# A change to a kernel

A Trainium2 kernel in raw Bass. Each change is traced through the code before it is run; then its result is given, and at the end why.

## The inputs

From the reference program:

~~~python
D_MODEL = 1024
BATCH = 1
SEQ = 512
DEPTH = 2
DEC_BATCH = 1
DEC_SEQ = 64
PAST_LEN = 256
CHUNK = 64
N_A = DEPTH // 2
N_B = DEPTH - N_A
POOL_WINDOWS = (2, 4, 8, 16)
POOL_GROUPS = len(POOL_WINDOWS)
POOL_WIDTH = D_MODEL // 2
POOL_GROUP_DIM = POOL_WIDTH // POOL_GROUPS
POOL_HIST = max(POOL_WINDOWS) - 1
FOX_HEAD_DIM = 64
FOX_WIDTH = D_MODEL // 2
FOX_HEADS = FOX_WIDTH // FOX_HEAD_DIM
MEM_TOKENS = 256
MEM_HEADS = 4
MEM_WIDTH = D_MODEL // 2
MEM_HEAD_DIM = MEM_WIDTH // MEM_HEADS
MIX_WIDTH = POOL_WIDTH + MEM_WIDTH
D_FF = ((8 * D_MODEL // 3 + 255) // 256) * 256
Q_BLOCK = 128
EPS = 1e-6
FORGET_BIAS_INIT = 3.0
FOX_SCALE = FOX_HEAD_DIM ** -0.5
MEM_SCALE = MEM_HEAD_DIM ** -0.5
kernel_name = 'yoco_pool_fox_stream_step'
_drawn_inputs = setup_inputs
def setup_inputs(seed: int = 0) -> dict:
    key = jax.random.key(seed)
    ks = iter(jax.random.split(key, 40))
    D = D_MODEL
    def nrm(shape, scale=1.0):
        return scale * jax.random.normal(next(ks), shape, jnp.float32)
    def gain(shape):
        return 1.0 + nrm(shape, 0.05)
    inp = {}
    inp['x_prompt'] = nrm((BATCH, SEQ, D))
    inp['x_sample'] = nrm((DEC_BATCH, DEC_SEQ, D))
    inp['state_pool'] = nrm((N_A, DEC_BATCH, POOL_HIST, POOL_WIDTH))
    inp['cache_fox_k'] = nrm((DEC_BATCH, PAST_LEN, FOX_HEADS, FOX_HEAD_DIM))
    inp['cache_fox_v'] = nrm((DEC_BATCH, PAST_LEN, FOX_HEADS, FOX_HEAD_DIM))
    inp['cache_fox_logf'] = jax.nn.log_sigmoid(FORGET_BIAS_INIT + nrm((DEC_BATCH, PAST_LEN, FOX_HEADS)))
    inp['cache_mem_k'] = nrm((DEPTH, DEC_BATCH, MEM_TOKENS, MEM_HEADS, MEM_HEAD_DIM))
    inp['cache_mem_v'] = nrm((DEPTH, DEC_BATCH, MEM_TOKENS, MEM_HEADS, MEM_HEAD_DIM))
    inp['mem_prompt'] = nrm((BATCH, MEM_TOKENS, D))
    inp['g_mix'] = gain((DEPTH, D))
    inp['w_in'] = nrm((DEPTH, D, MIX_WIDTH), D ** -0.5)
    inp['w_out'] = nrm((DEPTH, MIX_WIDTH, D), MIX_WIDTH ** -0.5)
    inp['q_norm_mem'] = gain((DEPTH, MEM_HEAD_DIM))
    inp['g_mem'] = gain((DEPTH, D))
    inp['w_mem_kv'] = nrm((DEPTH, D, 2 * MEM_WIDTH), D ** -0.5)
    inp['k_norm_mem'] = gain((DEPTH, MEM_HEAD_DIM))
    inp['w_pool'] = nrm((N_A, POOL_GROUPS, POOL_GROUP_DIM, POOL_GROUP_DIM), POOL_GROUP_DIM ** -0.5)
    inp['pool_scale'] = 1.0 + nrm((N_A, POOL_WIDTH), 0.1)
    inp['q_norm_fox'] = gain((N_B, FOX_HEAD_DIM))
    inp['g_kv'] = gain((D,))
    inp['w_kv'] = nrm((D, 2 * FOX_WIDTH + FOX_HEADS), D ** -0.5)
    inp['k_norm_fox'] = gain((FOX_HEAD_DIM,))
    inp['b_f'] = FORGET_BIAS_INIT + nrm((FOX_HEADS,), 0.1)
    inp['g_ffn'] = gain((DEPTH, D))
    inp['w_gu'] = nrm((DEPTH, D, 2 * D_FF), D ** -0.5)
    inp['w_down'] = nrm((DEPTH, D_FF, D), D_FF ** -0.5)
    return inp
def setup_inputs(seed=0):
    import zlib
    import numpy as np
    out = dict(_drawn_inputs(seed))
    spreads = {}
    factors = {'cache_fox_logf': 7.337, 'q_norm_mem': 8.0, 'q_norm_fox': 7.929}
    for name, (base, spread) in spreads.items():
        noise = np.random.default_rng([zlib.crc32(name.encode()), seed]).standard_normal(out[name].shape)
        drawn = base * np.exp(spread * noise) if base else spread * noise
        out[name] = __import__('jax').numpy.asarray(drawn.astype(out[name].dtype))
    for name, factor in factors.items():
        out[name] = (out[name] * factor).astype(out[name].dtype)
    return out
~~~

## The kernel

This version passes the check below. Parts that the changes do not touch are left out, as marked.

~~~python
from contextlib import ExitStack
import numpy as np
import concourse.bass as bass
from concourse import mybir
F32 = mybir.dt.float32
F32R = mybir.dt.float32r
BF16 = mybir.dt.bfloat16
ACT = mybir.ActivationFunctionType
ALU = mybir.AluOpType
AX = mybir.AxisListType
P = 128
EPS = 1e-6
WINDOWS = (2, 4, 8, 16)
NEG = -1.0e38
RAW_SLOTS = 4
SPLIT_SLOTS = 2
def at(base, per=0, i=0):
    if isinstance(i, int) or per == 0:
        return base + (per * i if per else 0)
    return i * per + base
class Step:
    def __init__(self, kind=None, p=None, g=None, view=None, ncol=None, moving=None, evac=None, c=None,
# ... lines 23 to 26 left out
        self.kind = kind
# ... lines 28 to 38 left out
        self.buf = buf
        self.width = width
# ... lines 41 to 43 left out
        self.block = block
# ... lines 45 to 66 left out
        self.last = last
# ... lines 68 to 70 left out
def encoder_kernel(nc, ins, outs):
    x_prompt, x_sample = ins["x_prompt"], ins["x_sample"]
    D = x_prompt.shape[2]
    L = x_prompt.shape[1]
    LS = x_sample.shape[1]
    T = L + LS
    KC = D // P
    DEPTH = ins["w_in"].shape[0]
    FF = ins["w_down"].shape[1]
    FC = FF // P
    MT_TOK = ins["mem_prompt"].shape[1]
    MK = MT_TOK // P
    HIST = ins["state_pool"].shape[2]
    PAST = ins["cache_fox_k"].shape[1]
    PK = PAST // P
    FH = ins["cache_fox_k"].shape[2]
    FD = ins["cache_fox_k"].shape[3]
    W2 = D // 2
    HC = W2 // P
    HALF = T // 2
    TT = L // P
    NT = TT + 1
    assert L % P == 0 and LS == 64 and DEPTH == 2 and HC == 4 and FD == 64 and FC % 2 == 0
    assert TT == 4 and MK == 2 and PK == 2 and HALF <= 512
    SUB = [(FC + 3 - s) // 4 for s in range(4)]
    SUB0 = [sum(SUB[:s]) for s in range(4)]
    assert sum(SUB) == FC and max(SUB) <= KC
    steps = []
    count = {"panel": 0, "acc": 0, "job": 0, "sq": 0, "xs": 0, "ys": 0, "unit": 0, "normed": 0, "store": 0,
             "zero": 0, "win": 0, "r": 0, "h": 0, "rm": 0, "msq": 0, "pool": 0, "bank": 0}
    panel_shape = []
    units_before, sq_of_norm, branch_bank = {}, {}, {}
    def take(what, n=1):
        count[what] += n
        if what == "job":
            for m in range(count["job"] - n, count["job"]):
                units_before[m] = count["unit"]
        return count[what] - n
    def add(kind, **f):
        s = Step(kind=kind, **f)
        steps.append(s)
        return s
    def panel(view, nk, ncol=P):
        p = take("panel")
        panel_shape.append((nk, ncol))
        return p
    def group(view, ncol, moving, evac, **f):
        p = panel(view, KC, ncol)
        g = take("acc")
        add("group", p=p, g=g, view=view, ncol=ncol, moving=moving, **f)
        add("evac", p=p, g=g, evac=evac, **f)
        return g
    def square(buf, c, g, width):
        return add("square", s=take("sq"), buf=buf, c=c, g=g, width=width).s
    def norm(s, buf, c, gain, width, block):
        n = add("norm", s=s, m=take("job"), n=take("normed"), buf=buf, c=c, gain=gain,
                width=width, block=block, layer=layer).n
        sq_of_norm[n] = s
        return n
    def turn(name, **f):
        return add("turn", name=name, m=take("job"), **f).m
    def store(name, **f):
        return add("store", name=name, o=take("store"), **f).o
    def resid(layer, which, nsub, pbase):
        f = dict(units=count["unit"], layer=layer, which=which, nsub=nsub, p=pbase, g=take("acc", KC), o=count["store"],
                 final=layer == DEPTH - 1 and which == "down", body=4 if nsub == 1 else 2)
        if f["final"]:
            f.update(m=take("job", KC))
        else:
            f.update(xs=take("xs", KC), s=take("sq", KC), z=take("zero"), rjob=rjob[0])
        add("resid", **f)
    rjob = [0]
    marks = {}
    def colsof(w, n0, n1):
        return lambda: w[:, :, n0:n1]
# ... lines 146 to 153 left out
        def chunk(kind, tiles, c, pairs):
            bank = take("bank")
            for n, pair in enumerate(pairs):
                units = []
                for h, t in pair:
                    keys = MT_TOK if kind == "mem" else (P * (t + 1) if t < TT else PAST + LS)
                    per = 1 if kind == "mem" else 2
                    units.append(Step(kind="unit", att=kind, u=take("unit"), h=h, t=t, c=h // per, e=h % per, per=per,
                                      nq=P if t < TT else LS, nk=keys, layer=layer, j=bank))
                twos.append(Step(kind="two", rows=units, first=not twos, last=n == len(pairs) - 1, layer=layer,
                                 j=bank, c=c, t=tiles, att=kind))
            return bank
        for kind, heads in branches:
# ... lines 167 to 175 left out
        before = dict(jobs=count["job"], s=count["sq"], g=count["acc"])
# ... lines 177 to 197 left out
        def spread(n):
            for _ in range(min(n, len(fill))):
                fill.pop(0)()
        def normed_head(kind, c, g, width, then=None):
            def squares(turn_):
                s = square(kind, c, g, width)
                norms.append(lambda: norm(s, kind, c, kind, width, kind in ("fq", "fk")))
                if then is not None:
                    thens.append(then)
            return squares
# ... lines 208 to 234 left out
        def mem_split(c):
            return lambda: add("mem_split", layer=layer, c=c, s=take("msq"), jobs=marks["memt", layer])
# ... lines 237 to 250 left out
                    def windows(turn_):
                        pn = take("pool")
                        add("windows", c=c, n=pn, g=count["acc"], o=take("win", c + 4))
                        def product_(turn_):
                            add("pool", c=c, m=take("job"), y=take("ys"), n=pn)
                        pend.append((turn_ + 1, product_, "pool"))
# ... lines 257 to 276 left out
            def make(c=c, kind=kind):
                g = group(colsof(w_mem[layer], c * P, (c + 1) * P), P, "m", kind, c=c % HC,
                          first=c == 0, xs=layer * KC, layer=layer)
                if kind == "mk":
                    pend.append((now + 1, normed_head("mk", c, g, MT_TOK,
                                                      lambda n_: lambda turn_: turn("mk", c=c, n=n_, layer=layer)), "sq"))
                else:
                    pend.append((now + 1, lambda turn_: turn("mv", c=c % HC, g=g, layer=layer), "turn"))
# ... lines 285 to 304 left out
                    def stored(n_):
                        def turned(turn_):
                            m = turn("fk", c=c, n=n_)
                            store("fk", c=c, m=m)
                        return turned
# ... lines 310 to 314 left out
                        def gates(turn_):
                            turn("gate", g=g)
                            add("log_sigmoid", m=count["job"])
                            store("logf")
                            turn("cfk")
                            turn("cmk", layer=layer)
                            pend.append((turn_ + 2, lambda t_: add("cumsum", m=take("job")), "cumsum"))
# ... lines 322 to 347 left out
    NPANEL = count["panel"]
    GATE_STEPS = 8
    F_STEPS = 7
    DVE_CONSTS = 6 + sum(w - 1 for w in WINDOWS)
    base = 16640
    ctx = ExitStack()
    with ctx:
        def place(name, shape, dt, offset):
            return nc.alloc_sbuf_tensor_at(name, shape, dt, offset=offset)
        XB = KC * T * 4
# ... lines 358 to 365 left out
        X = place("X", [P, KC, T], F32, o_x)
        XH = place("XH", [P, KC, T], F32R, o_xh)
        XL = place("XL", [P, KC, T], F32R, o_xh + XB)
        HH = place("HH", [P, FC, T], F32R, o_hh)
        HL = place("HL", [P, FC, T], F32R, o_hl)
        RAW = place("RAW", [P, RAW_SLOTS, KC, P], F32, o_raw)
        WH = place("WH", [P, SPLIT_SLOTS, KC, P], F32R, o_wh)
        WL = place("WL", [P, SPLIT_SLOTS, KC, P], F32R, o_wl)
        top = [o_e]
        def small(name, shape, dt):
            size = 2 if dt == BF16 else 4
            for n in shape[1:]:
                size *= n
            size = (size + 31) // 32 * 32
            t = place(name, shape, dt, top[0])
            top[0] += size
            assert top[0] <= 229344, name
            return t
        R = small("R", [P, T], F32)
        RM = small("RM", [P, MT_TOK], F32)
        SQ = small("SQ", [P, 2, T], F32)
        ACC = small("ACC", [P, T], F32)
        TG = small("TG", [P, T], F32)
        TU = small("TU", [P, T], F32)
        TGU = [TG, TU]
        MSQ = [slice(0, MT_TOK), slice(MT_TOK, 2 * MT_TOK)]
        IDENT = small("IDENT", [P, P], F32)
        ONES = small("ONES", [P, P], F32)
        BLK = small("BLK", [P, P], F32)
        IDB = small("IDB", [P, P], BF16)
        MASK = small("MASK", [P, P], BF16)
        NVEC = 8 * 7 + 4 + HC + 2
        VROW = small("VROW", [NVEC, P], F32)
        VEC = small("VEC", [P, NVEC], F32)
        GQ = small("GQ", [P, 4], F32)
        BF = small("BF", [FH, 1], F32)
        EPSC = small("EPSC", [P, 2], F32)
        INVC = small("INVC", [P, HC, 16], F32)
        STAT = small("STAT", [P, 3, 4], F32)
        FP = small("FP", [96, L + PAST + LS], BF16)
        NFP = small("NFP", [96, L + PAST + LS], BF16)
        CL = small("CL", [P, PK, FH], F32)
        G_MIX, G_FFN, G_KV, G_MEM = 0, 16, 32, 40
        QN_M, KN_M, PSC, QN_F, KN_F = 56, 58, 60, 64, 65
        a0 = o_hh + XB
        b0 = o_hl + XB
        c0 = o_xh
        MB = KC * MT_TOK * 4
        MH = place("MH", [P, KC, MT_TOK], F32R, a0)
        ML = place("ML", [P, KC, MT_TOK], F32R, b0)
        MTR = place("MTR", [P, KC, MT_TOK], F32, a0 + MB)
        MRAW = place("MRAW", [P, MK, D], F32, b0 + MB)
        UW = HIST + L + HIST + LS
        U = place("U", [P, HC, UW], F32, a0 + 2 * MB)
        FQ = place("FQ", [P, HC, T], F32, a0 + 2 * MB)
        o_l3 = a0 + 2 * MB + HC * UW * 4
        L3 = place("L3", [P, NT + PK, 96], F32, o_l3)
        WP = place("WP", [P, HC, P], F32, o_l3)
        TRI = place("TRI", [P, L], F32, o_l3 + (NT + PK) * 96 * 4)
        assert o_l3 + (NT + PK) * 96 * 4 + L * 4 <= o_hl
        ZQ = place("ZQ", [P, HC, T], F32, b0 + 2 * MB)
        o_cfv = b0 + 2 * MB + HC * T * 4
        CFV = place("CFV", [P, PK, W2], F32, o_cfv)
        HRAW = place("HRAW", [HIST, W2], F32, o_cfv)
        SEL = place("SEL", [96, FH, P], BF16, o_cfv + PK * W2 * 4)
        assert o_cfv + PK * W2 * 4 + FH * P * 2 <= o_raw
        PR = place("PR", [P, 6, 512], F32, a0)
        FT = place("FT", [96, L + PAST + LS], F32, a0)
        PT = place("PT", [P, 4, 512], F32, b0)
        STG = [place("STG0", [P, NT, P], F32, b0 + MB + 4096), place("STG1", [P, NT, P], F32, a0 + MB + 4096)]
        CMK = place("CMK", [P, MK, W2], F32, a0 + MB)
        CFK = place("CFK", [P, PK, W2], F32, a0 + MB + 4096)
        PST = place("PST", [HIST, 2, W2], F32, a0 + MB + 4096)
        CMV = place("CMV", [P, MK, W2], F32, b0 + MB)
        XR = place("XR", [P, TT, D], F32, o_hh)
        XRS = place("XRS", [LS, D], F32, o_hl)
        FK = place("FK", [P, HC, T], F32, c0)
        PW = place("PW", [P, 2, UW], F32, o_hl + XB // 2)
        o_vt = c0 + HC * T * 4
        VT = place("VT", [P, NT, W2], F32, o_vt)
        MKTOK = place("MKTOK", [P, MK, W2], F32, o_vt)
        PD = place("PD", [P, 2, T], F32, o_hh + XB // 2)
        o_c1 = o_vt + NT * W2 * 4
        CFKT = place("CFKT", [P, HC, PAST], F32, o_c1)
        MKT = place("MKT", [P, HC, MT_TOK], F32, o_c1 + 4096)
        MV = place("MV", [P, MK, W2], F32, o_c1 + 8192)
        CMKT = place("CMKT", [P, HC, MT_TOK], F32, o_c1 + 12288)
        YST = [place(f"YST{k}", [P, NT, P], F32, c0 + k * NT * P * 4) for k in range(2)]
        assert o_c1 + 16384 <= o_hh
        LG = small("LG", [P, 6, NT, FH], F32)
        ACCP = ctx.enter_context(nc.psum_tensor("ACCP", [P, 2, 2, 512], F32))
        MISC = ctx.enter_context(nc.psum_tensor("MISC", [P, 2, 2, 512], F32))
        def sem(name):
            return ctx.enter_context(nc.semaphore(name))
        raw_loaded = [sem(f"raw_loaded{i}") for i in range(RAW_SLOTS)]
        hi_ready, lo_ready = sem("hi_ready"), sem("lo_ready")
        panel_used, acc_free = sem("panel_used"), sem("acc_free")
        misc_done, misc_free = sem("misc_done"), sem("misc_free")
        sq_ready, sq_free = sem("sq_ready"), sem("sq_free")
        msq_ready, msq_free = sem("msq_ready"), sem("msq_free")
        half_taken = sem("half_taken")
        xh_ready, xl_ready = sem("xh_ready"), sem("xl_ready")
        yh_ready, yl_ready = sem("yh_ready"), sem("yl_ready")
        mh_ready, ml_ready = sem("mh_ready"), sem("ml_ready")
        r_ready, rm_ready = sem("r_ready"), sem("rm_ready")
        ln_done = sem("ln_done")
# ... lines 472 to 484 left out
        consts, consts_dve = sem("consts"), sem("consts_dve")
# ... lines 486 to 493 left out
        block = ctx.enter_context(nc.Block())
        def halves(w):
            return [(0, w)] if w <= 512 and w != T else [(0, HALF), (HALF, T)]
        def moving_of(kind):
            return {"x": (XH, XL, xl_ready, T), "y": (HH, HL, yl_ready, T),
                    "m": (MH, ML, ml_ready, MT_TOK)}[kind]
        def scores_bank(r):
            return MISC[0:r.nq, (r.u // 2) % 2, r.u % 2]
        def turned_bank(r, g):
            return ACCP[:, g % 2, r.u % 2]
        def values_bank(j, layer):
            return ACCP[:, (attend_g[layer] + 1) % 2, j % 2]
        attend_g = {s.two.layer: s.g for s in steps if s.kind == "scores"}
        BUF = {"q": ZQ, "fq": FQ, "mk": MKT, "fk": FK}
        def r_scale(act, a, m, r):
            for k, (lo, hi) in enumerate(halves(T)):
                a.activation(R[:, lo:hi], MISC[:, m % 2, k, 0:hi - lo], ACT.Ln, bias=EPSC[:, 0:1], scale=1.0 / D)\
                    .then_inc(misc_free if k else ln_done, 1)
            act.wait_ge(misc_free, m + 1)
            a.activation(R[:], R[:], ACT.Exp, scale=-0.5).then_inc(r_ready, 1)
# ... lines 514 to 564 left out
        def pool(s, dve, v):
            dve.wait_ge(yh_ready, s.y + 1)
            dve.wait_ge(misc_free, s.m + 1)
            v.tensor_tensor(HL[:, s.c], PD[:, s.n % 2], HH[:, s.c], ALU.subtract).then_inc(yl_pooled, 1)
        def scale_probs(two, dve, v):
            u, nq = two.rows[0].u, two.rows[0].nq
            dve.wait_ge(probs_ready, u + 2)
            v.reciprocal(STAT[0:nq, 2, u % 4:u % 4 + 2], STAT[0:nq, 1, u % 4:u % 4 + 2]).then_inc(recip_ready, 1)
            dve.wait_ge(recip_ready, u // 2 + 1)
            for r in two.rows:
                pr = PR[0:nq, r.u % 6, 0:r.nk]
                v.tensor_scalar(pr, pr, STAT[0:nq, 2, r.u % 4:r.u % 4 + 1], None, ALU.mult).then_inc(probs_normed, 1)
        VECTORS = [(G_MIX, G_MIX + 16, ins["g_mix"].rearrange("l (k p) -> (l k) p", p=P)),
# ... lines 578 to 583 left out
        def _(sp):
            def load(p, src, per=0, i=0):
                nk, ncol = panel_shape[p]
                src = src if not callable(src) else src()
                if p >= RAW_SLOTS:
                    sp.wait_ge(lo_ready, at(p - RAW_SLOTS + 1, per, i))
                sp.dma_start(RAW[:, p % RAW_SLOTS, 0:nk, 0:ncol], src).then_inc(raw_loaded[p % RAW_SLOTS], 16)
            for tt in range(TT):
                sp.dma_start(XR[:, tt], x_prompt[0, tt * P:(tt + 1) * P]).then_inc(xin_loaded[tt], 16)
                if tt == 0:
                    sp.dma_start(XRS[:], x_sample[0]).then_inc(xin_loaded[TT], 16)
            for n0, n1, src in VECTORS[4:]:
                sp.dma_start(VROW[n0:n1], src).then_inc(vec_loaded, 16)
            for e in range(2):
                sp.dma_start(VROW[QN_F:QN_F + 1, e * FD:(e + 1) * FD], ins["q_norm_fox"]).then_inc(vec_loaded, 16)
                sp.dma_start(VROW[KN_F:KN_F + 1, e * FD:(e + 1) * FD], ins["k_norm_fox"].rearrange("(a d) -> a d", a=1)).then_inc(vec_loaded, 16)
            load(0, next(s for s in steps if s.p == 0 and s.kind == "group").view)
            sp.wait_ge(xin_loaded[TT - 1], 16)
            for s in steps:
                if s.kind == "group":
                    if s.p:
                        load(s.p, s.view)
                elif s.kind == "resid" and s.which == "out":
                    with sp.Fori(0, KC // 4) as i:
                        cols = [sp.snap(i * (4 * P) + k * P) for k in range(4)]
                        for k in range(4):
                            load(s.p + k, w_out[s.layer][:, :, bass.ds(cols[k], P)], 4, i)
                elif s.kind == "resid":
                    with sp.Fori(0, KC) as i:
                        col = sp.snap(i * P)
                        for k in range(4):
                            load(s.p + k, w_down[s.layer][:, SUB0[k]:SUB0[k] + SUB[k], bass.ds(col, P)], 4, i)
                    if s.final:
                        sp.wait_ge(misc_free, s.m + KC)
                        sp.dma_start(outs["y_prompt"][0].rearrange("(t p) d -> p t d", p=P)[:, :, D - P:D],
                                     YST[1][:, 0:TT]).then_inc(y_last_stored, 16)
                elif s.kind == "up":
                    with sp.Fori(0, FC // 2) as i:
                        cols = [sp.snap(i * (2 * P) + (k // 2) * P + (k % 2) * FF) for k in range(4)]
                        for k in range(4):
                            load(s.p + k, w_gu[s.layer][:, :, bass.ds(cols[k], P)], 4, i)
# ... lines 625 to 641 left out
            def out(dst, src, stored):
                gp.dma_start(dst, src).then_inc(stored, 16)
# ... lines 644 to 708 left out
        def _(act):
# ... lines 710 to 712 left out
            def split_hi(q, per=0, i=0):
                if q >= NPANEL:
                    return
                nk, ncol = panel_shape[q]
                act.wait_ge(raw_loaded[q % RAW_SLOTS], at(16 * (q // RAW_SLOTS + 1), 4 * per, i))
                if q >= SPLIT_SLOTS:
                    act.wait_ge(panel_used, at(q - SPLIT_SLOTS + 1, per, i))
                a.activation(WH[:, q % SPLIT_SLOTS, 0:nk, 0:ncol], RAW[:, q % RAW_SLOTS, 0:nk, 0:ncol],
                             ACT.Copy).then_inc(hi_ready, 1)
            a.preload_act_table_set("natural_log_exp_and_others")
            for s in steps:
# ... lines 724 to 727 left out
                elif s.kind == "turn":
# ... lines 729 to 742 left out
                    elif s.name == "hist":
                        src = ps[:, 0, 0:HC * 16].rearrange("p (k t) -> p k t", t=16)[:, :, 0:HIST]
                        a.activation(U[:, :, HIST + L:2 * HIST + L], src, ACT.Copy).then_inc(misc_free, 1)
                    elif s.name == "mk":
                        a.activation(MKTOK[:, :, s.c * P:(s.c + 1) * P],
                                     ps[:, 0, 0:MT_TOK].rearrange("p (t c) -> p t c", c=P), ACT.Copy).then_inc(misc_free, 1)
                    elif s.name == "mv":
                        a.activation(MV[:, :, s.c * P:(s.c + 1) * P],
                                     ps[:, 0, 0:MT_TOK].rearrange("p (t c) -> p t c", c=P), ACT.Copy).then_inc(misc_free, 1)
                    elif s.name in ("cmk", "cfk"):
                        dst = CMKT if s.name == "cmk" else CFKT
# ... lines 754 to 767 left out
                    elif s.name == "gate":
                        act.wait_ge(consts_dve, DVE_CONSTS)
                        a.activation(LG[:, 1, 0:TT], ps[:, 0, 0:TT * FH].rearrange("p (t h) -> p t h", h=FH), ACT.Copy).then_inc(ln_done, 1)
                        a.activation(LG[0:LS, 1, TT], ps[0:LS, 0, TT * FH:NT * FH], ACT.Copy).then_inc(misc_free, 1)
                elif s.kind == "square":
# ... lines 773 to 775 left out
                    else:
                        act.wait_ge(misc_free, NT + 1)
                        src = X[:, s.c]
                    if s.s >= 2:
                        act.wait_ge(sq_free, s.s - 1)
                    a.activation(SQ[:, s.s % 2, 0:s.width], src, ACT.Square).then_inc(sq_ready, 1)
                elif s.kind == "split_x0":
                    act.wait_ge(misc_free, NT + 1)
                    a.activation(XH[:, s.c], X[:, s.c], ACT.Copy, scale=VEC[:, G_MIX + s.c:G_MIX + s.c + 1]).then_inc(xh_ready, 1)
                elif s.kind == "split_kv":
                    a.activation(HH[:, s.c], X[:, s.c], ACT.Copy, scale=VEC[:, G_KV + s.c:G_KV + s.c + 1]).then_inc(yh_ready, 1)
                elif s.kind == "mem_split":
                    act.wait_ge(misc_free, s.jobs)
                    if s.s >= 2:
                        act.wait_ge(msq_free, s.s - 1)
                    a.activation(TU[:, MSQ[s.s % 2]], MTR[:, s.c], ACT.Square).then_inc(msq_ready, 1)
                    v = G_MEM + KC * s.layer + s.c
                    a.activation(MH[:, s.c], MTR[:, s.c], ACT.Copy, scale=VEC[:, v:v + 1]).then_inc(mh_ready, 1)
                elif s.kind in ("r", "rm"):
                    act.wait_ge(misc_done, s.m + 1)
                    if s.kind == "r":
                        r_scale(act, a, s.m, s.r)
                    else:
                        a.activation(RM[:], MISC[:, s.m % 2, 0, 0:MT_TOK], ACT.Ln, bias=EPSC[:, 0:1], scale=1.0 / D).then_inc(misc_free, 1)
                        act.wait_ge(misc_free, s.m + 1)
                        a.activation(RM[:], RM[:], ACT.Exp, scale=-0.5).then_inc(rm_ready, 1)
                elif s.kind == "norm":
                    act.wait_ge(misc_done, s.m + 1)
                    n = FD if s.block else P
                    hv = halves(s.width)
# ... lines 806 to 808 left out
                    act.wait_ge(misc_free, s.m + 1)
                    a.activation(SQ[:, s.s % 2, 0:s.width], SQ[:, s.s % 2, 0:s.width], ACT.Exp, scale=-0.5).then_inc(inv_ready, 1)
                elif s.kind == "pool":
                    act.wait_ge(misc_done, s.m + 1)
                    scale = VEC[:, PSC + s.c:PSC + s.c + 1]
                    for k, (lo, hi) in enumerate(halves(T)):
                        a.activation(HH[:, s.c, lo:hi], MISC[:, s.m % 2, k, 0:hi - lo], ACT.Copy, scale=scale).then_inc(yh_ready if k else ln_done, 1)
                    for k, (lo, hi) in enumerate(halves(T)):
                        a.activation(PD[:, s.n % 2, lo:hi], MISC[:, s.m % 2, k, 0:hi - lo], ACT.Copy, scale=scale).then_inc(misc_free if k else ln_done, 1)
                elif s.kind == "log_sigmoid":
                    act.wait_ge(gate_steps, 1)
# ... lines 820 to 865 left out
                    def take_y(k, turn_, i, s=s):
                        act.wait_ge(misc_done, at(s.m + turn_ + 1, s.body, i))
                        if turn_ >= 0:
                            if not isinstance(i, int) or i or turn_ > 1:
                                act.wait_ge(y_stored[k], at(32 * (turn_ // 2), 32, i))
                        elif not isinstance(i, int) or i > 1:
                            act.wait_ge(y_stored[k], at(-32, 32, i))
                        ps = MISC[:, (s.m + turn_) % 2]
                        a.activation(YST[k][:, 0:TT], ps[:, 0].rearrange("p (t c) -> p t c", c=P), ACT.Copy).then_inc(ln_done, 1)
                        a.activation(YST[k][0:LS, TT], ps[0:LS, 1, 0:P], ACT.Copy).then_inc(misc_free, 1)
# ... lines 876 to 904 left out
                elif s.kind == "up":
                    def up_body(i, first, last, s=s):
                        for k in range(4):
                            if last:
                                split_hi(s.p + 4 * i + k + 2)
                            else:
                                split_hi(s.p + k + 2, 4, i)
                            if first and k == 0:
                                act.wait_ge(misc_done, s.m + 1)
                                r_scale(act, a, s.m, s.r)
                                a.preload_act_table_set("silu_and_others")
                            j = i * 2 + k // 2
                            if k % 2 == 0:
                                act.wait_ge(acc_free, at(s.g + k + 1, 4, i))
                                a.activation(TG[:], TG[:], ACT.Silu).then_inc(silu_done, 1)
                            else:
                                act.wait_ge(h_ready, at(s.j + k // 2 + 1, 2, i))
                                a.activation(HH[:, j], TU[:], ACT.Copy).then_inc(hh_ready, 1)
                    up_body(0, True, False)
                    with act.Fori(1, FC // 2 - 1) as i:
                        up_body(i, False, False)
                    up_body(FC // 2 - 1, False, True)
                    a.preload_act_table_set("natural_log_exp_and_others")
        @block.vector
        def _(dve):
            v = nc.vector
            v.memset(ONES[:], 1.0).then_inc(consts_dve, 1)
            v.memset(BLK[:], 0.0).then_inc(consts_dve, 1)
            v.memset(EPSC[:], EPS).then_inc(consts_dve, 1)
            v.memset(LG[:], 0.0).then_inc(consts_dve, 1)
            dve.wait_ge(consts_dve, 2)
            v.memset(BLK[0:FD, 0:FD], 1.0).then_inc(consts_dve, 1)
            v.memset(BLK[FD:P, FD:P], 1.0).then_inc(consts_dve, 1)
            for gi, w in enumerate(WINDOWS):
                for t in range(w - 1):
                    v.memset(INVC[:, gi, t:t + 1], 1.0 / (t + 1)).then_inc(consts_dve, 1)
            v.memset(U[:, :, 0:HIST], 0.0).then_inc(pads_ready, 1)
            def split_lo(q, per=0, i=0):
                if q >= NPANEL:
                    return
                nk, ncol = panel_shape[q]
                dve.wait_ge(hi_ready, at(q + 1, per, i))
                v.tensor_tensor(WL[:, q % SPLIT_SLOTS, 0:nk, 0:ncol], RAW[:, q % RAW_SLOTS, 0:nk, 0:ncol],
                                WH[:, q % SPLIT_SLOTS, 0:nk, 0:ncol], ALU.subtract).then_inc(lo_ready, 1)
            def split_lo_x(dst, x, gain, hi):
                return v.scalar_tensor_tensor(dst, x, gain, hi, ALU.mult, ALU.subtract)
            def sum_squares(q, width, first, acc, per=0, i=0):
                dve.wait_ge(sq_ready, at(q + 1, per, i))
                if first:
                    return v.tensor_copy(acc, SQ[:, q % 2, 0:width]).then_inc(sq_free, 1)
                dve.wait_ge(sq_free, at(q, per, i))
                return v.tensor_tensor(acc, acc, SQ[:, q % 2, 0:width], ALU.add).then_inc(sq_free, 1)
            for s in steps:
                if s.kind == "first_panel":
                    split_lo(s.p)
                elif s.kind == "group":
                    split_lo(s.p + 2)
                elif s.kind == "square" and s.g is None:
                    sum_squares(s.s, T, s.c == 0, ACC[:])
                elif s.kind == "split_x0":
                    dve.wait_ge(xh_ready, s.xs + 1)
                    split_lo_x(XL[:, s.c], X[:, s.c], VEC[:, G_MIX + s.c:G_MIX + s.c + 1], XH[:, s.c]).then_inc(xl_ready, 1)
                elif s.kind == "split_kv":
                    dve.wait_ge(yh_ready, s.ys + 1)
                    split_lo_x(HL[:, s.c], X[:, s.c], VEC[:, G_KV + s.c:G_KV + s.c + 1], HH[:, s.c]).then_inc(yl_ready, 1)
                elif s.kind == "mem_split":
                    dve.wait_ge(msq_ready, s.s + 1)
                    if s.c == 0:
                        v.tensor_copy(TG[:, 0:MT_TOK], TU[:, MSQ[s.s % 2]]).then_inc(msq_free, 1)
                    else:
                        dve.wait_ge(msq_free, s.s)
                        v.tensor_tensor(TG[:, 0:MT_TOK], TG[:, 0:MT_TOK], TU[:, MSQ[s.s % 2]], ALU.add).then_inc(msq_free, 1)
                    dve.wait_ge(mh_ready, KC * s.layer + s.c + 1)
                    vv = G_MEM + KC * s.layer + s.c
                    split_lo_x(ML[:, s.c], MTR[:, s.c], VEC[:, vv:vv + 1], MH[:, s.c]).then_inc(ml_ready, 1)
                elif s.kind == "norm":
# ... lines 981 to 984 left out
                    if s.n == 0:
                        dve.wait_ge(gate_act, 2)
                    v.scalar_tensor_tensor(b, b, gain, SQ[:, s.s % 2, 0:s.width], ALU.mult, ALU.mult).then_inc(sq_free, 1)
                elif s.kind == "evac":
                    evac(s, dve, v)
# ... lines 990 to 993 left out
                elif s.kind == "log_sigmoid":
# ... lines 995 to 997 left out
                    dve.wait_ge(gate_act, 3)
                    v.tensor_scalar(LG[:, 4], LG[:, 3], 1.0, None, ALU.add).then_inc(gate_steps, 1)
                    dve.wait_ge(gate_steps, 2)
                    v.scalar_tensor_tensor(LG[:, 3], LG[:, 4], -1.0, LG[:, 3], ALU.add, ALU.subtract).then_inc(gate_steps, 1)
                    v.reciprocal(LG[:, 2], LG[:, 4]).then_inc(gate_steps, 1)
                    dve.wait_ge(gate_steps, 4)
# ... lines 1004 to 1018 left out
                    def link(ins):
                        n[0] += 1
                        ins.then_inc(f_steps, 1)
                        dve.wait_ge(f_steps, n[0])
# ... lines 1023 to 1081 left out
                elif s.kind == "up":
                    def up_body(i, first, last, s=s):
                        for k in range(4):
                            if last:
                                split_lo(s.p + 4 * i + k + 2)
                            else:
                                split_lo(s.p + k + 2, 4, i)
                            if first and k == 0:
                                dve.wait_ge(r_ready, s.r + 1)
                            j = i * 2 + k // 2
                            dve.wait_ge(panel_used, at(s.p + k + 1, 4, i))
                            dst = TG if k % 2 == 0 else TU
                            for hf, (lo, hi) in enumerate(halves(T)):
                                v.tensor_tensor(dst[:, lo:hi], ACCP[:, (s.g + k) % 2, hf, 0:hi - lo], R[:, lo:hi],
                                                ALU.mult).then_inc(acc_free if hf else half_taken, 1)
                            if k % 2:
                                dve.wait_ge(acc_free, at(s.g + k + 1, 4, i))
                                dve.wait_ge(silu_done, at(s.j + k // 2 + 1, 2, i))
                                v.tensor_tensor(TU[:], TG[:], TU[:], ALU.mult).then_inc(h_ready, 1)
                                dve.wait_ge(hh_ready, at(s.j + k // 2 + 1, 2, i))
                                v.tensor_tensor(HL[:, j], TU[:], HH[:, j], ALU.subtract).then_inc(hl_ready, 1)
                    up_body(0, True, False)
                    with dve.Fori(1, FC // 2 - 1) as i:
# ... lines 1105 to 1107 left out
        def _(pe):
            t = nc.tensor
            def product(p, g, nk, ncol, hi, lo, width, k0, first, last, per=0, i=0, ready=None, r=None, order=None):
                pe.wait_ge(lo_ready, at(p + 1, per, i))
                q = p % SPLIT_SLOTS
# ... lines 1113 to 1125 left out
            def misc_ready(m, per=0, i=0):
                if m >= 2 or per:
                    pe.wait_ge(misc_free, at(m - 1, per, i))
                if units_before.get(m, 0):
                    pe.wait_ge(probs_ready, units_before[m])
                    pe.wait_ge(pt_ready, units_before[m])
            def turn_blocks(m, blocks):
                for k, (dst, src, n) in enumerate(blocks):
                    last = t.transpose(dst, src, IDENT[0:n, 0:n])
                last.then_inc(misc_done, 1)
            def sums(m, mat, src, width):
                hv = halves(width)
                for k, (lo, hi) in enumerate(hv):
                    last = t.matmul(MISC[:, m % 2, k, 0:hi - lo], mat[:], src[:, lo:hi], start=True, stop=True)
                last.then_inc(misc_done, 1)
            def sum_of_squares(s):
                misc_ready(s.m)
                pe.wait_ge(sq_free, s.s)
                sums(s.m, ONES, ACC, T)
            pe.wait_ge(consts, 6)
            pe.wait_ge(consts_dve, DVE_CONSTS)
            for s in steps:
                if s.kind == "group":
                    hi, lo, sem_, width = moving_of(s.moving)
                    if s.g >= 2:
# ... lines 1151 to 1153 left out
                elif s.kind == "turn":
# ... lines 1155 to 1170 left out
                    elif s.name == "mk":
                        pe.wait_ge(sq_free, sq_of_norm[s.n] + 1)
                        turn_blocks(s.m, [(ps[:, 0, k * P:(k + 1) * P], MKT[:, s.c, k * P:(k + 1) * P], P) for k in range(MK)])
                    elif s.name == "mv":
# ... lines 1175 to 1190 left out
                    elif s.name in ("fk", "fv"):
                        if s.name == "fk":
                            pe.wait_ge(sq_free, sq_of_norm[s.n] + 1)
                            src = FK[:, s.c]
                        else:
# ... lines 1196 to 1202 left out
                                    + [(ps[0:LS, 0, TT * FH:NT * FH], TG[0:FH, L:T], FH)])
                elif s.kind == "r" and s.layer:
                    sum_of_squares(s)
                elif s.kind == "rm":
                    misc_ready(s.m)
                    pe.wait_ge(ml_ready, KC * (s.r + 1))
                    sums(s.m, ONES, TG, MT_TOK)
                elif s.kind == "norm":
                    misc_ready(s.m)
                    pe.wait_ge(sq_ready, s.s + 1)
                    sums(s.m, BLK if s.block else ONES, SQ[:, s.s % 2], s.width)
                elif s.kind == "pool":
                    pe.wait_ge(pooled_in, s.n + 1)
                    pe.wait_ge(wp_loaded, 16)
                    misc_ready(s.m)
                    sums(s.m, WP[:, s.c], PD[:, s.n % 2], T)
                elif s.kind == "cumsum":
# ... lines 1220 to 1225 left out
                    for k in range(PK):
                        t.matmul(MISC[0:96, s.m % 2, 1, k * P:n], L3[:, NT + k], TRI[:, 0:n - k * P], start=k == 0, stop=False)
                    t.matmul(MISC[0:96, s.m % 2, 1, PAST:n], L3[0:LS, TT], TRI[0:LS, 0:LS], start=False, stop=True).then_inc(misc_done, 1)
                elif s.kind == "scores":
                    two = s.two
# ... lines 1231 to 1237 left out
                    if two.att == "mem":
                        for r in two.rows:
                            kt = MKT if r.t < TT else CMKT
                            t.matmul(scores_bank(r)[:, 0:r.nk], ZQ[:, r.h, r.t * P:r.t * P + r.nq], kt[:, r.h],
                                     start=True, stop=True).then_inc(scores_ready, 1)
                    else:
                        for part in range(2 if two.t == TT else 1):
# ... lines 1245 to 1254 left out
                        for r in two.rows:
                            S = scores_bank(r)
# ... lines 1257 to 1276 left out
                    def tiles_of(r):
                        if r.att == "mem":
                            vt = MV if r.t < TT else CMV
                            return [(vt[:, k, r.h * P:(r.h + 1) * P], P) for k in range(MK)]
                        cols = slice(r.h * FD, (r.h + 1) * FD)
                        if r.t < TT:
                            return [(VT[:, k, cols], P) for k in range(r.t + 1)]
                        return [(CFV[:, k, cols], P) for k in range(PK)] + [(VT[0:LS, TT, cols], LS)]
                    def value(r, k, n_tiles):
                        rows = slice(0, P) if r.att == "mem" else slice(r.e * FD, (r.e + 1) * FD)
                        vk, n = tiles_of(r)[k]
                        c0_ = r.t * P if r.t < TT else r.c * LS
                        return t.matmul(values_bank(two.j, two.layer)[rows, c0_:c0_ + r.nq], vk,
                                        PT[0:n, r.u % 4, k * P:k * P + r.nq], start=k == 0, stop=k == n_tiles - 1)
# ... lines 1291 to 1308 left out
                    def y_turn(k, turn_, i, s=s):
                        m = s.m + turn_
                        misc_ready(m, s.body, i)
                        pe.wait_ge(acc_free, at(s.g + turn_ + 1, s.body, i))
                        ps = MISC[:, m % 2]
                        turn_blocks(m, [(ps[:, 0, b * P:(b + 1) * P], TGU[k][:, b * P:(b + 1) * P], P) for b in range(TT)]
                                    + [(ps[0:LS, 1, 0:P], TGU[k][:, L:T], P)])
# ... lines 1316 to 1335 left out
                elif s.kind == "up":
                    def up_body(i, first, s=s):
                        for k in range(4):
                            pe.wait_ge(acc_free, at(s.g + k - 1, 4, i))
                            product(s.p + k, s.g + k, KC, P, XH, XL, T, 0, True, True, 4, i,
                                    [(xl_ready, s.xs + c + 1) for c in range(KC)] if first and k == 0 else None)
                            if first and k == 0:
                                misc_ready(s.m)
                                pe.wait_ge(sq_free, s.s)
                                sums(s.m, ONES, ACC, T)
                    up_body(0, True)
                    with pe.Fori(1, FC // 2) as i:
                        up_body(i, False)
_INS = ["x_prompt", "x_sample", "state_pool", "cache_fox_k", "cache_fox_v", "cache_fox_logf", "cache_mem_k",
        "cache_mem_v", "mem_prompt", "g_mix", "w_in", "w_out", "q_norm_mem", "g_mem", "w_mem_kv", "k_norm_mem",
        "w_pool", "pool_scale", "q_norm_fox", "g_kv", "w_kv", "k_norm_fox", "b_f", "g_ffn", "w_gu", "w_down"]
def kernel(**inputs):
    import concourse.bacc as bacc
    from concourse.bass_utils import run_bass_kernel_spmd
    B, L, D = inputs["x_prompt"].shape
    DB, LS, _ = inputs["x_sample"].shape
    NA, _, HIST, PW = inputs["state_pool"].shape
    _, _, FH, FD = inputs["cache_fox_k"].shape
    DEPTH, _, M, MHEADS, MD = inputs["cache_mem_k"].shape
# ... lines 1360 to 1368 left out
    for name in _INS:
        a = np.ascontiguousarray(inputs[name])
        arrays[f"in_{name}"] = a
        ins[name] = nc.dram_tensor(f"in_{name}", a.shape, mybir.dt.from_np(a.dtype), kind="ExternalInput").ap()
    outs = {name: nc.dram_tensor(f"out_{name}", shape, F32, kind="ExternalOutput").ap() for name, shape in shapes.items()}
# ... lines 1374 to 1377 left out
~~~

## The check

Each version is built for the chip and then run in the instruction-level simulator with its race detector on. The run must end, and the outputs must be finite and agree with the reference within bounds. A version can fail by a data race, a semaphore race, a deadlock, NaN or inf, wrong values, a read of memory that it has not written, or a refusal by the build. The simulator fills memory that was never written with NaN and refuses most reads of bytes that still belong to an earlier tile. The race detector takes semaphore waits and drains, with what follows from them, as order. Queue order serves between TensorE's matmuls and transposes, except in the row-tile case below; on another engine it does not order a compute instruction's write after an earlier compute instruction's read, whatever the distance. It also counts as data races, when nothing orders them, two engines on one PSUM bank and 32-partition quadrant, reads included; two matmuls from different row tiles of one tiling mode into one bank and quadrant; and two Pool instructions in which different Q7 cores both read or both write the same 16 partitions, the cores being counted from each operand's start partition. A wait on an engine's compute instruction covers its earlier compute instructions. Most reads of SBUF or PSUM bytes last written under another tensor's name are refused, padding included.

## Change 1, to the kernel above

~~~diff
--- before.py
+++ after.py
@@ -97,9 +97,9 @@
     assert sum(SUB) == FC and max(SUB) <= KC
     steps = []
     count = {"panel": 0, "acc": 0, "job": 0, "sq": 0, "xs": 0, "ys": 0, "unit": 0, "normed": 0, "store": 0,
-             "zero": 0, "win": 0, "r": 0, "h": 0, "rm": 0, "msq": 0, "pool": 0, "bank": 0}
+             "zero": 0, "win": 0, "r": 0, "h": 0, "rm": 0, "msq": 0, "pool": 0, "bank": 0, "split_sq": 0}
     panel_shape = []
-    units_before, sq_of_norm, branch_bank = {}, {}, {}
+    units_before, sq_of_norm, job_of_norm, branch_bank = {}, {}, {}, {}
     def take(what, n=1):
         count[what] += n
         if what == "job":
@@ -121,11 +121,12 @@
         add("evac", p=p, g=g, evac=evac, **f)
         return g
     def square(buf, c, g, width):
-        return add("square", s=take("sq"), buf=buf, c=c, g=g, width=width).s
+        return add("square", s=take("sq"), n=None if g is None else take("split_sq"), buf=buf, c=c, g=g, width=width).s
     def norm(s, buf, c, gain, width, block):
         n = add("norm", s=s, m=take("job"), n=take("normed"), buf=buf, c=c, gain=gain,
                 width=width, block=block, layer=layer).n
         sq_of_norm[n] = s
+        job_of_norm[n] = count["job"] - 1
         return n
     def turn(name, **f):
         return add("turn", name=name, m=take("job"), **f).m
@@ -383,15 +384,17 @@
             return t
         R = small("R", [P, T], F32)
         RM = small("RM", [P, MT_TOK], F32)
+        SQL = place("SQL", [P, 2, T], F32R, top[0])
         SQ = small("SQ", [P, 2, T], F32)
+        SQH = small("SQH", [P, T], F32R)
         ACC = small("ACC", [P, T], F32)
         TG = small("TG", [P, T], F32)
         TU = small("TU", [P, T], F32)
         TGU = [TG, TU]
         MSQ = [slice(0, MT_TOK), slice(MT_TOK, 2 * MT_TOK)]
         IDENT = small("IDENT", [P, P], F32)
-        ONES = small("ONES", [P, P], F32)
-        BLK = small("BLK", [P, P], F32)
+        ONES = small("ONES", [P, P], F32R)
+        BLK = small("BLK", [P, P], F32R)
         IDB = small("IDB", [P, P], BF16)
         MASK = small("MASK", [P, P], BF16)
         NVEC = 8 * 7 + 4 + HC + 2
@@ -402,7 +405,6 @@
         EPSC = small("EPSC", [P, 2], F32)
         INVC = small("INVC", [P, HC, 16], F32)
         STAT = small("STAT", [P, 3, 4], F32)
-        FP = small("FP", [96, L + PAST + LS], BF16)
         NFP = small("NFP", [96, L + PAST + LS], BF16)
         CL = small("CL", [P, PK, FH], F32)
         G_MIX, G_FFN, G_KV, G_MEM = 0, 16, 32, 40
@@ -421,6 +423,7 @@
         o_l3 = a0 + 2 * MB + HC * UW * 4
         L3 = place("L3", [P, NT + PK, 96], F32, o_l3)
         WP = place("WP", [P, HC, P], F32, o_l3)
+        FP = place("FP", [96, L + PAST + LS], BF16, o_l3)
         TRI = place("TRI", [P, L], F32, o_l3 + (NT + PK) * 96 * 4)
         assert o_l3 + (NT + PK) * 96 * 4 + L * 4 <= o_hl
         ZQ = place("ZQ", [P, HC, T], F32, b0 + 2 * MB)
@@ -462,6 +465,7 @@
         panel_used, acc_free = sem("panel_used"), sem("acc_free")
         misc_done, misc_free = sem("misc_done"), sem("misc_free")
         sq_ready, sq_free = sem("sq_ready"), sem("sq_free")
+        sqh_ready, sql_ready = sem("sqh_ready"), sem("sql_ready")
         msq_ready, msq_free = sem("msq_ready"), sem("msq_free")
         half_taken = sem("half_taken")
         xh_ready, xl_ready = sem("xh_ready"), sem("xl_ready")
@@ -779,6 +783,10 @@
                     if s.s >= 2:
                         act.wait_ge(sq_free, s.s - 1)
                     a.activation(SQ[:, s.s % 2, 0:s.width], src, ACT.Square).then_inc(sq_ready, 1)
+                    if s.g is not None:
+                        if s.n:
+                            act.wait_ge(misc_done, job_of_norm[s.n - 1] + 1)
+                        a.activation(SQH[:, 0:s.width], src, ACT.Square).then_inc(sqh_ready, 1)
                 elif s.kind == "split_x0":
                     act.wait_ge(misc_free, NT + 1)
                     a.activation(XH[:, s.c], X[:, s.c], ACT.Copy, scale=VEC[:, G_MIX + s.c:G_MIX + s.c + 1]).then_inc(xh_ready, 1)
@@ -928,13 +936,13 @@
         @block.vector
         def _(dve):
             v = nc.vector
-            v.memset(ONES[:], 1.0).then_inc(consts_dve, 1)
-            v.memset(BLK[:], 0.0).then_inc(consts_dve, 1)
+            v.memset(ONES[:].bitcast(F32), 1.0).then_inc(consts_dve, 1)
+            v.memset(BLK[:].bitcast(F32), 0.0).then_inc(consts_dve, 1)
             v.memset(EPSC[:], EPS).then_inc(consts_dve, 1)
             v.memset(LG[:], 0.0).then_inc(consts_dve, 1)
             dve.wait_ge(consts_dve, 2)
-            v.memset(BLK[0:FD, 0:FD], 1.0).then_inc(consts_dve, 1)
-            v.memset(BLK[FD:P, FD:P], 1.0).then_inc(consts_dve, 1)
+            v.memset(BLK[0:FD, 0:FD].bitcast(F32), 1.0).then_inc(consts_dve, 1)
+            v.memset(BLK[FD:P, FD:P].bitcast(F32), 1.0).then_inc(consts_dve, 1)
             for gi, w in enumerate(WINDOWS):
                 for t in range(w - 1):
                     v.memset(INVC[:, gi, t:t + 1], 1.0 / (t + 1)).then_inc(consts_dve, 1)
@@ -961,6 +969,11 @@
                     split_lo(s.p + 2)
                 elif s.kind == "square" and s.g is None:
                     sum_squares(s.s, T, s.c == 0, ACC[:])
+                elif s.kind == "square":
+                    dve.wait_ge(sq_ready, s.s + 1)
+                    dve.wait_ge(sqh_ready, s.n + 1)
+                    v.tensor_tensor(SQL[:, s.s % 2, 0:s.width], SQ[:, s.s % 2, 0:s.width], SQH[:, 0:s.width],
+                                    ALU.subtract).then_inc(sql_ready, 1)
                 elif s.kind == "split_x0":
                     dve.wait_ge(xh_ready, s.xs + 1)
                     split_lo_x(XL[:, s.c], X[:, s.c], VEC[:, G_MIX + s.c:G_MIX + s.c + 1], XH[:, s.c]).then_inc(xl_ready, 1)
@@ -1136,12 +1149,12 @@
             def sums(m, mat, src, width):
                 hv = halves(width)
                 for k, (lo, hi) in enumerate(hv):
-                    last = t.matmul(MISC[:, m % 2, k, 0:hi - lo], mat[:], src[:, lo:hi], start=True, stop=True)
+                    last = t.matmul(MISC[:, m % 2, k, 0:hi - lo], mat, src[:, lo:hi], start=True, stop=True)
                 last.then_inc(misc_done, 1)
             def sum_of_squares(s):
                 misc_ready(s.m)
                 pe.wait_ge(sq_free, s.s)
-                sums(s.m, ONES, ACC, T)
+                sums(s.m, ONES[:].bitcast(F32), ACC, T)
             pe.wait_ge(consts, 6)
             pe.wait_ge(consts_dve, DVE_CONSTS)
             for s in steps:
@@ -1206,11 +1219,15 @@
                 elif s.kind == "rm":
                     misc_ready(s.m)
                     pe.wait_ge(ml_ready, KC * (s.r + 1))
-                    sums(s.m, ONES, TG, MT_TOK)
+                    sums(s.m, ONES[:].bitcast(F32), TG, MT_TOK)
                 elif s.kind == "norm":
                     misc_ready(s.m)
-                    pe.wait_ge(sq_ready, s.s + 1)
-                    sums(s.m, BLK if s.block else ONES, SQ[:, s.s % 2], s.width)
+                    pe.wait_ge(sql_ready, s.n + 1)
+                    mat = BLK if s.block else ONES
+                    for k, (lo, hi) in enumerate(halves(s.width)):
+                        t.matmul(MISC[:, s.m % 2, k, 0:hi - lo], mat[:], SQH[:, lo:hi], start=True, stop=False)
+                        last = t.matmul(MISC[:, s.m % 2, k, 0:hi - lo], mat[:], SQL[:, s.s % 2, lo:hi], start=False, stop=True)
+                    last.then_inc(misc_done, 1)
                 elif s.kind == "pool":
                     pe.wait_ge(pooled_in, s.n + 1)
                     pe.wait_ge(wp_loaded, 16)
@@ -1342,7 +1359,7 @@
                             if first and k == 0:
                                 misc_ready(s.m)
                                 pe.wait_ge(sq_free, s.s)
-                                sums(s.m, ONES, ACC, T)
+                                sums(s.m, ONES[:].bitcast(F32), ACC, T)
                     up_body(0, True)
                     with pe.Fori(1, FC // 2) as i:
                         up_body(i, False)
~~~

### Trace

1. The diff, hunk by hunk.
- Hunk 1: new counter `split_sq`, new table `job_of_norm`.
- Hunk 2: `square` takes `n` from `split_sq` when `g` is set; `norm` records its job number.
- Hunk 3: `SQL` (F32R, [P, 2, T]) is placed on the bytes of `SQ`; new `SQH` (F32R, [P, T]); `ONES` and `BLK` become F32R.
- Hunks 4 and 5: `FP` leaves the `small` area and is placed at `o_l3`, over `L3` and `WP`.
- Hunk 6: semaphores `sqh_ready`, `sql_ready`.
- Hunk 7: ScalarE writes a second square into `SQH`, behind a wait on `misc_done`.
- Hunk 8: the memsets write `ONES` and `BLK` through `bitcast(F32)`.
- Hunk 9: VectorE writes `SQL = SQ - SQH`.
- Hunk 10: `sums` uses `mat` in place of `mat[:]`.
- Hunk 11: the `rm` sum uses the bitcast; the `norm` sum becomes two accumulating F32R matmuls per half, waiting on `sql_ready` instead of `sq_ready`.
- Hunk 12: the `up` sum uses the bitcast.

2. Space. T = 512 + 64 = 576. `SQH` adds 576 × 4 = 2304 bytes. `FP` removes (512 + 256 + 64) × 2 = 1664 bytes. The net growth is 640 bytes. The lines that set `o_e` are left out, so the total against `top[0] <= 229344` cannot be formed. `SQL` is placed at `top[0]` without advancing it and has the 4608 bytes of `SQ`.

3. Does `job_of_norm[s.n - 1]` exist, and do the two numberings agree? In `normed_head`, each `square(kind, c, g, width)` appends one `norm` to `norms`. If norms are made in append order, split square n pairs with norm n. The table is complete before any engine body is traced. The lines that empty `norms` are left out.

4. Can the new ScalarE wait deadlock? Square n waits for `misc_done >= job_of_norm[n-1] + 1`, which needs TensorE to have run norm n-1. TensorE needs `sql_ready >= n`, which VectorE gives after `sqh_ready >= n`, from square n-1, earlier on ScalarE. It also needs `misc_ready(m)`: `misc_free >= m - 1`, given by ScalarE steps for jobs up to m-2. If norm n-1 precedes square n in `steps`, every one of these is earlier in the list and the wait is met. If square n came first, with an intervening job still to be freed behind it, ScalarE would block itself. The step order is in omitted lines, so this stays open as a risk.

5. `SQH` is one buffer. Square 0 writes it with no wait, as its first use. Square n overwrites it after two readers of round n-1: the VectorE subtract and the TensorE matmuls. The last matmul increments `misc_done`, and a wait on it covers the earlier matmuls. Those waited for `sql_ready >= n`, which the subtract increments. `act.wait_ge(misc_done, job_of_norm[s.n - 1] + 1)` therefore orders both readers.

6. The slot `s.s % 2`, one round. ScalarE writes `SQ` after `sq_free >= s.s - 1`. VectorE waits `sq_ready >= s.s + 1` and `sqh_ready >= s.n + 1`, reads the bytes as `SQ` and writes the same bytes as `SQL`, element for element. TensorE waits `sql_ready >= s.n + 1` and reads them as `SQL`, the name last written. ScalarE, after `misc_done >= s.m + 1`, writes the logarithm (lines 806 to 808, left out), and the printed `Exp` reads and writes `SQ[:, s.s % 2, 0:s.width]`. That read needs the logarithm to have rewritten the same columns under `SQ`; the passing code needs the same data flow for right values, and the columns that `SQL` renames are exactly `0:s.width`. For width 256 the columns 256 to 575 are untouched by both. `sum_squares` reads only after a fresh `Square` into `SQ`. Names hold.

7. The second read of `src`. For `g` set the source lines are left out; the VectorE norm later overwrites `b` in place. That write follows an `inv_ready`-type signal from a later ScalarE instruction, through a wait in omitted lines, and a wait on a later instruction covers the `SQH` square.

8. PSUM flags in `norm`. With T = 576, halves are (0, 288) and (288, 576), in banks k = 0 and k = 1 of `MISC[:, m % 2]`. Each bank gets `start=True` then `start=False`, back to back on the same columns. The Trainium skill, PSUM — Partial Sum Buffer, states that the first flag clears the written-bits of its own bank and that the same matmul then sets them on the elements it writes, so the second matmul adds. The value is hi plus lo, equal to the old sum within rounding.

9. `sums` now passes `mat`. The callers with `ONES` pass `ONES[:].bitcast(F32)`, an access pattern. The `pool` caller passes `WP[:, s.c]`, already one. The dispatch `s.kind == "r" and s.layer` leaves the layer-0 `r` sum to lines left out; the diff does not alter them, and whether they name `ONES` is not printed.

10. Operand legality. In `norm`, `mat[:]` is consumed as F32R, yet its only writers are `v.memset(ONES[:].bitcast(F32), 1.0)` and the like, which write with an F32 output type. Every other F32R operand (`WH`, `WL`, `XH`, `XL`, `HH`, `HL`, `MH`, `ML`, `SQH`, `SQL`) is produced by an instruction whose output is F32R. The Trainium skill, DMA: Bandwidth & Descriptors, treats a float32r destination as a cast, so the type is distinct from float32. Whether the build refuses an F32R matmul operand written as F32, or `SQL` bytes also written as F32 under `SQ`, the Trainium skill does not say. The values 0.0 and 1.0 are exact in either type.

11. `FP` over `L3`. `L3` spans (5 + 2) × 96 × 4 = 2688 bytes from `o_l3`; `FP` takes the first 1664 on partitions 0 to 95, which is `L3[:, 0:4]` and a third of `L3[:, 4]`. `TRI` begins at 2688 and is clear. The `cumsum` matmuls read `L3[:, NT + k]` and `L3[0:LS, TT]`, the latter inside the overlap (bytes 1536 to 1920). The last of them increments `misc_done`. The writer of `FP` is in omitted lines near `link` and `FT`. If `FP` derives from the cumsum result through `FT`, its write follows `misc_done` and so all reads of `L3`. An early initialisation of `FP`, were there one, would be overwritten under `WP` and `L3`. The diff touches none of those lines, so this remains unresolved. `WP` is last read by the layer-0 `pool` sums, before `L3` reuses the bytes.

12. Weighing. No printed line gives a certain race, deadlock or stale read: steps 5 and 6 close on quoted waits, and step 8 on the `start` flags. The risks that remain include a build refusal over F32-written F32R operands, the `FP` overlap, and the step order behind the new wait. None follows from printed lines. The riskiest new access is the overwrite of `SQH`, closed by `act.wait_ge(misc_done, job_of_norm[s.n - 1] + 1)`. The forecast is a pass, with a refusal by the build as the likeliest alternative.

Verdict before the run: it passes the check (chance of passing: 52 in 100).

### Result

The version passed the check. It also gave the right result on a Trainium2 chip.

## Why change 1 passed

A near version read memory that it had not written, or went out of bounds:

~~~text
RuntimeError: Attempt to read data for sbuf tensor ONESR_66 (id: 23) accessed memory that's potentially conflicting with
  - ONES_67 (line 357, 
~~~

From that version to this one:

~~~diff
--- before.py
+++ after.py
@@ -394,6 +394,5 @@
         MSQ = [slice(0, MT_TOK), slice(MT_TOK, 2 * MT_TOK)]
         IDENT = small("IDENT", [P, P], F32)
-        ONESR = place("ONESR", [P, P], F32R, top[0])
-        ONES = small("ONES", [P, P], F32)
+        ONES = small("ONES", [P, P], F32R)
         BLK = small("BLK", [P, P], F32R)
         IDB = small("IDB", [P, P], BF16)
@@ -938,5 +937,5 @@
         def _(dve):
             v = nc.vector
-            v.memset(ONES[:], 1.0).then_inc(consts_dve, 1)
+            v.memset(ONES[:].bitcast(F32), 1.0).then_inc(consts_dve, 1)
             v.memset(BLK[:].bitcast(F32), 0.0).then_inc(consts_dve, 1)
             v.memset(EPSC[:], EPS).then_inc(consts_dve, 1)
@@ -1151,10 +1150,10 @@
                 hv = halves(width)
                 for k, (lo, hi) in enumerate(hv):
-                    last = t.matmul(MISC[:, m % 2, k, 0:hi - lo], mat[:], src[:, lo:hi], start=True, stop=True)
+                    last = t.matmul(MISC[:, m % 2, k, 0:hi - lo], mat, src[:, lo:hi], start=True, stop=True)
                 last.then_inc(misc_done, 1)
             def sum_of_squares(s):
                 misc_ready(s.m)
                 pe.wait_ge(sq_free, s.s)
-                sums(s.m, ONES, ACC, T)
+                sums(s.m, ONES[:].bitcast(F32), ACC, T)
             pe.wait_ge(consts, 6)
             pe.wait_ge(consts_dve, DVE_CONSTS)
@@ -1221,9 +1220,9 @@
                     misc_ready(s.m)
                     pe.wait_ge(ml_ready, KC * (s.r + 1))
-                    sums(s.m, ONES, TG, MT_TOK)
+                    sums(s.m, ONES[:].bitcast(F32), TG, MT_TOK)
                 elif s.kind == "norm":
                     misc_ready(s.m)
                     pe.wait_ge(sql_ready, s.n + 1)
-                    mat = BLK if s.block else ONESR
+                    mat = BLK if s.block else ONES
                     for k, (lo, hi) in enumerate(halves(s.width)):
                         t.matmul(MISC[:, s.m % 2, k, 0:hi - lo], mat[:], SQH[:, lo:hi], start=True, stop=False)
@@ -1361,5 +1360,5 @@
                                 misc_ready(s.m)
                                 pe.wait_ge(sq_free, s.s)
-                                sums(s.m, ONES, ACC, T)
+                                sums(s.m, ONES[:].bitcast(F32), ACC, T)
                     up_body(0, True)
                     with pe.Fori(1, FC // 2) as i:
~~~

The change needs the matrix of ones in two types: F32R for the new `norm` matmuls against `SQH` and `SQL`, and F32 for the remaining `sums` calls. The deciding rule is the check's own, and the message shows it: most reads of SBUF bytes last written under another tensor's name are refused.

The near version placed a second tensor, `ONESR = place("ONESR", [P, P], F32R, top[0])`, on the bytes of `ONES`. Its printed writer was `v.memset(ONES[:], 1.0)`, so the matmul behind `mat = BLK if s.block else ONESR` read bytes owned by `ONES`. The message names that pair, `ONESR_66` against `ONES_67`.

The passing version keeps one name: `ONES = small("ONES", [P, P], F32R)`, written by `v.memset(ONES[:].bitcast(F32), 1.0)`, read as `mat[:]` in `norm` and as `ONES[:].bitcast(F32)` in `sums`. The bitcast changes the type and leaves the name.

The alias `SQL` over `SQ` stands in both versions and is protected, because the VectorE subtract writes columns `0:s.width` as `SQL` before `pe.wait_ge(sql_ready, s.n + 1)` lets TensorE read them. The single buffer `SQH` is protected by `act.wait_ge(misc_done, job_of_norm[s.n - 1] + 1)`.

In the near version the bytes held 1.0, so the refusal is likely the checker's only; that version on a chip is not run.

The trace in hindsight. Steps 5 and 6 hold: the `misc_done` wait orders the `SQH` overwrite, and `SQL` is written under its own name before its read. Step 11 is false in one detail: it places `L3[0:LS, TT]`, bytes 1536 to 1920, inside the overlap, but `FP` ends at byte 1664, so only the first 128 of those 384 bytes overlap. No step tested the name under which `ONES` is written, which is what the near version broke; step 10 treated it as a type question only. Steps 2, 3, 4, 7, 9 and 11, and the logarithm in step 6, rested on left-out lines; step 7 guessed the signal that orders the overwrite of `b`. The result settles the open doubts: the build accepts the F32R operands `ONES` and `BLK` with their memsets through `bitcast(F32)`, the space fits, the new wait does not deadlock, and `FP` over `L3` and `WP` raises neither a race nor a refused read.

To carry over. When a change needs one SBUF buffer in two dtypes, check that every read uses the tensor name that last wrote the bytes. A `bitcast` of one tensor keeps the name, while most reads of a second tensor placed at the same offset need its own ordered write first.
